# A change to a kernel

A Trainium2 kernel in raw Bass. Each change is traced through the code before it is run; then its result is given, and at the end why.

## The inputs

From the reference program:

~~~python
D_MODEL = 1024
BATCH = 1
SEQ = 1024
DEPTH = 2
DEC_BATCH = 8
DEC_SEQ = 1
PAST_LEN = 2048
PAGE_SIZE = 128
N_MIXERS = 2
HEAD_DIM = 64
RWKV_HEADS = D_MODEL // HEAD_DIM
DECAY_LORA = 64
AAA_LORA = 64
GATE_LORA = 128
N_MIX_VEC = 6
ATT_HEADS = D_MODEL // HEAD_DIM
KV_HEADS = 4
GROUP = ATT_HEADS // KV_HEADS
WINDOW = 128
ATT_BLOCK = 128
ROPE_DIM = HEAD_DIM // 4
ROPE_THETA = 500000.0
D_FF = 4 * D_MODEL
N_RWKV = (DEPTH + N_MIXERS - 1) // N_MIXERS
N_ATTN = DEPTH // N_MIXERS
NORM_EPS = 1e-6
LNX_EPS = 64e-5
N_ADA = 6
kernel_name = 'rwkv7_swa_sink_hybrid_decode_step'
~~~

The reference program's inputs, by name, type and shape:

~~~text
x_prompt: float32 [1, 1024, 1024]
x_sample: float32 [8, 1, 1024]
c_prompt: float32 [1, 1024]
c_sample: float32 [8, 1024]
state_wkv: float32 [1, 8, 16, 64, 64]
state_shift: float32 [1, 8, 1024]
cache_k: float32 [1, 8, 128, 4, 64]
cache_v: float32 [1, 8, 128, 4, 64]
norm1_g: float32 [2, 1024]
norm2_g: float32 [2, 1024]
ada_w: float32 [2, 1024, 6144]
ada_b: float32 [2, 6144]
mlp_up: float32 [2, 1024, 4096]
mlp_down: float32 [2, 4096, 1024]
final_g: float32 [1024]
rw_mix: float32 [1, 6, 1024]
rw_wr: float32 [1, 1024, 1024]
rw_wk: float32 [1, 1024, 1024]
rw_wv: float32 [1, 1024, 1024]
rw_wo: float32 [1, 1024, 1024]
rw_w0: float32 [1, 1024]
rw_w1: float32 [1, 1024, 64]
rw_w2: float32 [1, 64, 1024]
rw_a0: float32 [1, 1024]
rw_a1: float32 [1, 1024, 64]
rw_a2: float32 [1, 64, 1024]
rw_g1: float32 [1, 1024, 128]
rw_g2: float32 [1, 128, 1024]
rw_kk: float32 [1, 1024]
rw_ka: float32 [1, 1024]
rw_rk: float32 [1, 16, 64]
rw_lnx_g: float32 [1, 1024]
rw_lnx_b: float32 [1, 1024]
at_wqkv: float32 [1, 1024, 1536]
at_bqkv: float32 [1, 1536]
at_wo: float32 [1, 1024, 1024]
at_sink: float32 [1, 16]
~~~

## The kernel

This version passes the check below. Parts that the changes do not touch are left out, as marked.

~~~python
from contextlib import ExitStack, contextmanager
import numpy as np
import concourse.bass as bass
from concourse import mybir
F32 = mybir.dt.float32
F32R = mybir.dt.float32r
ALU = mybir.AluOpType
ACT = mybir.ActivationFunctionType
AX = mybir.AxisListType.X
D = 1024
DB = D // 128
SEQ = 1024
DEC = 8
NV = 1 + DEC
TOK = SEQ + DEC
NT = 3
TT = TOK // NT
# ... lines 18 to 37 left out
for _t, _rows in enumerate(PARAM_TABLES):
# ... lines 39 to 48 left out
def shape_constants():
# ... lines 50 to 73 left out
    wide = np.concatenate([start, cos, sin], 1).astype(np.float32)
    q, k = np.arange(128)[:, None], np.arange(256)[None, :]
    mask = np.where((k - 128 <= q) & (k - 128 >= q - WIN), 0, -1e30).astype(np.float32)
    return {"const_small": const, "const_wide": wide, "const_mask": mask}
# ... lines 78 to 86 left out
class Net:
# ... lines 88 to 90 left out
    def retire(self):
        if self.done:
            self.nc.clear_and_free_semaphores(self.done)
        self.done = []
@contextmanager
def stage(net):
    net.sems = []
    yield
    net.done = net.sems
def tiles(ap, n=TT):
    return ap.rearrange("p (n t) -> p n t", t=n)
def build(nc, io):
    with ExitStack() as root:
        net = Net()
        net.nc, net.io, net.done = nc, io, []
        def sb(name, shape, dt=F32):
            return root.enter_context(nc.sbuf_tensor(name, shape, dt))
        net.const = sb("const", [128, CONST_N])
        net.param = sb("param", [128, 3 * 128])
        net.mod = sb("mod", [128, 2 * N_ADA * DB, NV])
        net.csil = sb("c_silu", [128, DB, 32])
        net.gain = sb("gain", [128, 4, DB, NV])
        net.ysmp = net.gain[:, 0, :, 0:DEC]
        def scratch(name, shape):
            return nc.dram_tensor(name, shape, F32).ap()
        net.scratch = scratch
        net.x_saved = scratch("x_saved", [128, DB, TOK])
        net.hx_saved = scratch("hx_saved", [128, DB, 1 + TOK])
        net.sL, net.sA, net.sG, net.sRt, net.sAt, net.sBt, net.sKt, net.sVc, net.sBV = (
            scratch("scr_" + n, [DB, 128, TOK]) for n in ("L", "A", "G", "Rt", "At", "Bt", "Kt", "Vc", "BV"))
        net.sM = scratch("scr_M", [NCH, DB, 128, C])
        net.sT = scratch("scr_T", [NCH, DB, 128, C])
        net.sV = scratch("scr_V", [TOK, D])
        net.sYc = scratch("scr_Yc", [DB, 128, Y_PAD * C + SEQ])
        net.sSmp = scratch("scr_Smp", [5, DEC, D])
# ... lines 126 to 133 left out
        net.early = lambda q: [net.shared[:, (3 * q + i) * TT:(3 * q + i + 1) * TT] for i in range(3)]
        with ExitStack() as rwkv:
# ... lines 136 to 138 left out
            with ExitStack() as mixed:
                net.omix = mixed.enter_context(nc.sbuf_tensor("omix", [128, 48], F32))
                net.sprevH, net.sprevL = (mixed.enter_context(nc.sbuf_tensor(f"sprev{n}", [128, DB, DEC], F32R)) for n in "HL")
# ... lines 142 to 144 left out
                net.XH, net.XL = (mixed.enter_context(nc.sbuf_tensor(f"hx{n}", [128, DB, 1 + TOK], F32R)) for n in "HL")
                net.HH, net.HL = net.XH[:, :, 1:1 + TOK], net.XL[:, :, 1:1 + TOK]
                with ExitStack() as lora:
                    with ExitStack() as first:
                        net.kraw = first.enter_context(nc.sbuf_tensor("kvr_raw", [128, 2, DB, 128], F32))
                        net.kwH, net.kwL = (first.enter_context(nc.sbuf_tensor(f"kvr_w{n}", [128, 2, DB, 128], F32R)) for n in "HL")
                    net.lwH, net.lwL = (lora.enter_context(nc.sbuf_tensor(f"lora_w{n}", [128, 2, DB, LORA], F32R)) for n in "HL")
                    with ExitStack() as first:
                        net.s_lateS = nc.alloc_semaphore(name="late_shift")
                        net.X = first.enter_context(nc.sbuf_tensor("X0", [128, DB, TOK], F32))
                        net.hx = first.enter_context(nc.sbuf_tensor("hx", [128, DB, 1 + TOK], F32))
                        with stage(net):
# ... lines 157 to 160 left out
                mixed.enter_context(nc.sbuf_tensor("kvr_weights", [128, 6 * DB * 128], F32))
# ... lines 162 to 165 left out
                net.s_late, net.s_lateX = (nc.alloc_semaphore(name=n) for n in ("late", "late_X"))
# ... lines 167 to 171 left out
        net.X = sb("X", [128, DB, TOK])
        net.wH = sb("wH", [128, 2, DB, 128], F32R)
# ... lines 174 to 184 left out
            stage_last(net)
        net.retire()
        nc.all_engine_barrier()
# ... lines 188 to 193 stand in the diff
        nc = net.nc
        self.net, self.slots = net, slots
        sem = lambda name: net.semaphore(f"{tag}_{name}")
        self.ring = ctx.enter_context(nc.sbuf_tensor(f"{tag}_ring", [128, slots, self.GROUP], F32)) if ring is None else ring
        self.strips = [ctx.enter_context(nc.sbuf_tensor(f"{tag}_strip{i}", [128, 512], F32))[:] for i in range(strips)] if strip is None else [strip]
        self.acc = ctx.enter_context(nc.psum_tensor(f"{tag}_acc", [128, 512], F32)) if acc is None else acc
        self.accT = ctx.enter_context(nc.psum_tensor(f"{tag}_accT", [128, 4, 128], F32)) if accT is None else accT
        self.s_w = [sem(f"w{k}") for k in range(slots)]
        self.s_used, self.s_acc, self.s_strip, self.s_accT, self.s_mod = sem("used"), sem("acc"), sem("strip"), sem("accT"), sem("mod")
    def load_row(self, sp, g, k, layer, column):
        sp.wait_ge(self.s_used, g * DB + k + 1)
        w = self.net.io["ada_w"][layer, k * 128:(k + 1) * 128, column:column + self.GROUP]
        sp.dma_start(self.ring[:, k % self.slots, :], w).then_inc(self.s_w[k % self.slots], 16)
    def ready(self, pe, g):
        pe.wait_ge(self.s_strip, g + 1)
    def row(self, pe, g, k):
        s = k % self.slots
        pe.wait_ge(self.s_w[s], g * 16 * (DB // self.slots) + 16 * (k // self.slots + 1))
        for q in range(4):
            ins = pe.matmul(self.acc[32 * q:32 * q + 32, :], self.net.csil[:, k, :], self.ring[:, s, 512 * q:512 * q + 512], start=(k == 0), stop=(k == DB - 1), tile_position=(0, 32 * q), skip_group_check=True)
        ins.then_inc(self.s_used, 1)
    def finish(self, pe, g):
        pe.wait_ge(self.s_used, (g + 1) * DB + self.slots)
        pe.sem_inc(self.s_acc, 1)
# ... lines 218 to 224 left out
    def strips_out(self, act, g):
        act.wait_ge(self.s_acc, g + 1)
# ... lines 227 to 232 left out
def add_ada_bias(dve, net, first, n, done):
    at = PARAM_AT["ada_b"] + first
    m = net.mod[:, first:first + n, :]
    dve.tensor_tensor(m, m, net.param[:, at:at + n].unsqueeze(2).to_broadcast([128, n, NV]), ALU.add).then_inc(done, 1)
def make_gain(dve, net, slot, done):
    layer = slot // 2
    scale = mod_part(net, layer, (1, 4)[slot % 2])
    at = PARAM_AT[("norm1_g", "norm2_g")[slot % 2]] + DB * layer
    g = net.param[:, at:at + DB].unsqueeze(2).to_broadcast([128, DB, NV])
    dve.scalar_tensor_tensor(out=net.gain[:, slot], in0=scale, scalar=1.0, in1=g, op0=ALU.add, op1=ALU.mult).then_inc(done, 1)
def mod_part(net, layer, part):
    at = (layer * N_ADA + part) * DB
# ... lines 245 to 259 left out
def stage_tail(net, layer):
    nc, io = net.nc, net.io
# ... lines 262 to 266 left out
    at_unit = {what: u for u, what in enumerate(order)}
    ups = [what for what in order if what[0] == "u"]
    piece_of = {what: i for i, what in enumerate(ups)}
# ... lines 270 to 275 left out
    number = {what: w for w, what in enumerate(panels)}
    ring = [what for what in panels if what[0] != "o" and not (what[0] == "d" and what[1] >= LAST + 2) and what not in (("kv", 0), ("kv", 1))]
    ring_of = {what: r for r, what in enumerate(ring)}
    last_unit, added = {}, []
    for u, (kind, p, _) in enumerate(order):
# ... lines 281 to 284 left out
    third = [slice(t * TT, (t + 1) * TT) for t in range(NT)]
# ... lines 286 to 292 left out
    with ExitStack() as ctx:
        def sb(name, shape, dt=F32):
            return ctx.enter_context(nc.sbuf_tensor(f"t{layer}_{name}", shape, dt))
        def sem(name):
            return net.semaphore(f"t{layer}_{name}")
        def bank(name):
            return ctx.enter_context(nc.psum_tensor(f"t{layer}_{name}", [128, 512], F32))
# ... lines 300 to 308 left out
        EARLY, HERE, OWN = (DB + 2, 0, 2) if layer == 0 else (0, 2, 2)
        s_lowD = sem("lowD")
        s_high, s_low, s_done, s_add, s_smp = sem("high"), sem("low"), sem("done"), sem("add"), sem("smp")
# ... lines 312 to 314 left out
        s_xn, s_xs, s_xs2, s_aff, s_nh, s_nl = sem("xn"), sem("xs"), sem("xs2"), sem("aff"), sem("nh"), sem("nl")
# ... lines 316 to 368 left out
        def _(sp):
# ... lines 370 to 401 left out
            w = EARLY + 2 * HERE
            row = 0
            while w < len(panels):
# ... lines 405 to 412 left out
                if r in row_after:
                    if row == 0:
                        sp.wait_ge(s_nl, 3 * DB)
                    if row % DB == 0 and row:
                        sp.wait_ge(ada.s_mod, row // DB + 1)
                    ada.load_row(sp, row // DB, row % DB, 1, row // DB * Ada.GROUP)
                    row += 1
# ... lines 420 to 424 left out
            else:
                sp.wait_ge(s_nl, 3 * DB)
                sp.dma_start(fg, io["final_g"].rearrange("(a d) -> a d", a=1).to_broadcast([128, D])).then_inc(s_fg, 16)
                for i, (at, n) in enumerate(TILES):
# ... lines 429 to 434 left out
        def _(pool):
            for w, (kind, p) in enumerate(panels):
# ... lines 437 to 447 left out
                pool.tensor_tensor(low, raw_of(w), high.bitcast(F32), ALU.subtract).then_inc(s_low, 1)
# ... lines 449 to 452 left out
        def _(pe):
# ... lines 454 to 468 left out
            def freed(u):
                if order[u][0] == "u":
                    pe.wait_ge(s_relu, piece_of[order[u]] + 1)
                elif order[u][0] == "kv":
                    pe.wait_ge(s_kv, u - at_unit["kv", 0, 0] + 1)
                else:
                    pe.wait_ge(s_add, added[u])
# ... lines 476 to 545 left out
        def _(act):
            def high(w):
# ... lines 548 to 551 left out
                elif w >= 2 * HERE:
                    act.wait_ge(s_raw[w % 2], 16 * ((w - EARLY - 2 * HERE) // 2 + 1))
# ... lines 554 to 586 left out
            def normed(i, t, b):
                q = (i * NT + t) * DB + b
                x, n = xn[q % 2], TT if t < NT - 1 else PROMPT
                act.wait_ge(s_xn, q + 1)
# ... lines 591 to 627 left out
            def key_or_value(u):
# ... lines 629 to 632 left out
                act.wait_ge(s_xn, (NT + t + 1) * DB)
# ... lines 634 to 707 left out
        def _(dve):
# ... lines 709 to 732 left out
            def mean(i, t):
                n = i * NT + t
                dve.wait_ge(s_one, n + 1)
                if n:
                    dve.wait_ge(s_xn, n * DB)
# ... lines 738 to 741 left out
            def normalise(i, t, b):
# ... lines 743 to 747 left out
                dve.tensor_tensor(x, X[:, b, third[t]], rs, ALU.mult).then_inc(s_xn, 1)
                if t == NT - 1:
                    dve.wait_ge(s_xn, q + 1)
# ... lines 751 to 757 left out
            def norm_low(i, t, b):
# ... lines 759 to 761 left out
                dve.tensor_tensor(low[:, b, third[t]], xn[q % 2], high[:, b, third[t]].bitcast(F32), ALU.subtract).then_inc(s_nl, 1)
# ... lines 763 to 776 left out
            def own_low(w):
                high, low = place("o", w)
                dve.wait_ge(s_high, w + 1)
                dve.tensor_tensor(low, raw_of(w), high.bitcast(F32), ALU.subtract).then_inc(s_lowD, 1)
            def prep_low(q):
                t, b = q // DB, q % DB
                dve.wait_ge(s_ph, q + 1)
                dve.tensor_tensor(HL[:, b, third[t]], prep(q)[0], HH[:, b, third[t]].bitcast(F32), ALU.subtract).then_inc(s_pl, 1)
# ... lines 785 to 788 left out
            def low(i):
                _, p, t = ups[i]
                dve.wait_ge(s_gh, i + 1)
                dve.tensor_tensor(GL[:, p % DB, third[t]], gsq[:, i % 3, :], GH[:, p % DB, third[t]].bitcast(F32), ALU.subtract).then_inc(s_gl, 1)
# ... lines 793 to 910 left out
def stage_last(net):
    nc, io = net.nc, net.io
# ... lines 913 to 936 left out
    def lows_at(r, name, p):
        ps = rounds[r][1]
# ... lines 939 to 945 left out
    for r, (pair, ps, mid) in enumerate(rounds):
# ... lines 947 to 951 left out
        at = len(jobs)
# ... lines 953 to 971 left out
    turn, before, piece_at = {}, {}, {}
    for r, (_, ps, _) in enumerate(rounds):
# ... lines 974 to 993 left out
    with ExitStack() as ctx:
        def sb(name, shape, dt=F32):
            return ctx.enter_context(nc.sbuf_tensor(f"t1_{name}", shape, dt))
        def sem(name):
            return net.semaphore(f"t1_{name}")
        def bank(name):
            return ctx.enter_context(nc.psum_tensor(f"t1_{name}", [128, 512], F32))
# ... lines 1001 to 1013 left out
        def pieces(at, of=area):
# ... lines 1015 to 1077 left out
        s_done, s_add, s_smp, s_x = sem("done"), sem("add"), sem("smp"), [sem(f"x{q}") for q in range(4)]
        s_ph, s_pl = sem("ph"), sem("pl")
        s_sq, s_first, s_sum, s_one, s_mean, s_root, s_rs = sem("sq"), sem("first"), sem("sum"), sem("one"), sem("mean"), sem("root"), sem("rs")
        s_xn, s_xs, s_xs2, s_aff = sem("xn"), sem("xs"), sem("xs2"), sem("aff")
# ... lines 1082 to 1147 left out
        def _(pool):
            def low(w):
                pool.wait_ge(s_high, w + 1)
                high, to = slot(w)
                pool.tensor_tensor(to, raw_unit(unit_of(weights[w])), high.bitcast(F32), ALU.subtract).then_inc(s_low, 1)
            def down_low(r, i):
                low(weight_at["d", r, i])
            for m in range(2, DB):
                pool.wait_ge(s_ohigh, m - 1)
                high, to = wo_place(m)
                pool.tensor_tensor(to, panel_raw(m), high.bitcast(F32), ALU.subtract).then_inc(s_olow, 1)
            q11, q12, q21, q22, extra = (raw_unit(n) for n in range(5))
            for r, (_, _, mid) in enumerate(rounds):
                low(weight_at["p", r, "P1"])
                pool.wait_ge(s_unit[2], 16 * (r + 1))
                pool.tensor_tensor(q11, q11, q21, ALU.subtract).then_inc(s_wsum, 1)
# ... lines 1164 to 1173 left out
                pool.tensor_tensor(extra, q22, q11, ALU.subtract).then_inc(s_wsum, 1)
# ... lines 1175 to 1177 left out
                pool.tensor_tensor(q12, q12, extra, ALU.subtract).then_inc(s_wsum, 1)
# ... lines 1179 to 1191 left out
        def _(pe):
# ... lines 1193 to 1216 left out
            def product(u):
                _, r, name, p = jobs[u]
                w, n, c = weight_at["p", r, name], turn[r, p], PRODUCTS.index(name)
                ps = rounds[r][1]
                half = r < HALVES
                pe.wait_ge(s_low, w + 1)
                if name == "P1":
                    out = lead(r, p)
                    if r:
                        pe.wait_ge(s_p1, turn[before[r, p], p] + 1 if r > HALVES else turn[r, ps[0]])
                elif name == "P2":
                    out = second(r, p)
                    if r:
                        pe.wait_ge(s_r11, turn[before[r, p], p] + 1 if r > HALVES else turn[r, ps[0]])
# ... lines 1231 to 1251 left out
            def hidden(u):
                _, r, m, _, (a, z) = jobs[u]
                w, n = weight_at["d", r, m // 2], mid_bank[u]
                s, ps = r - 1, rounds[r - 1][1]
# ... lines 1256 to 1258 left out
                if n < 4:
                    pe.wait_ge((s_c21, s_c12)[n % 2], turn[s, ps[0] if n < 2 else ps[-1]] + 1)
# ... lines 1261 to 1297 left out
        def _(act):
# ... lines 1299 to 1330 left out
            def normed(q, k):
                b, n = (ORDER[k], TQ) if q < 3 else (k, PROMPT)
                x = plain_place(q, b)[:, 0:n]
                act.wait_ge(s_xn, q * DB + (k + 1 if q < 3 else k // 4 + 1))
# ... lines 1335 to 1414 left out
            for u in range(4 * DB, len(jobs)):
                what = jobs[u]
                if what[0] == "p":
                    _, r, name, p = what
                    ps = rounds[r][1]
# ... lines 1420 to 1422 left out
                    if name == "P6" and p == ps[0]:
                        at, end = mids[r]
                        act.wait_ge(s_done, end if end > at else 4 * DB)
                        for x in ps:
# ... lines 1427 to 1440 left out
                    if p == ps[-1]:
# ... lines 1442 to 1453 left out
        def _(dve):
# ... lines 1455 to 1479 left out
            def normalise(q, k):
# ... lines 1481 to 1484 left out
                dve.tensor_tensor(plain_place(q, b), X[:, b, quarter[q]], rs[q % 2], ALU.mult).then_inc(s_xn, 1)
            def token_sum(n):
# ... lines 1487 to 1491 left out
                if j == 0:
                    ins = dve.tensor_tensor(t1, t3, b11, ALU.subtract)
                elif j == 1:
                    ins = dve.tensor_tensor(t3, b22, t3, ALU.subtract)
                elif j == 2:
                    dve.wait_ge(s_t, n - 1)
                    ins = dve.tensor_tensor(t2, b22, t1, ALU.subtract)
                else:
                    dve.wait_ge(s_t, n)
                    ins = dve.tensor_tensor(t4, b21, t2, ALU.subtract)
                ins.then_inc(s_t, 1)
            def combined_low(n):
# ... lines 1504 to 1507 left out
                dve.tensor_tensor(low, combined(0, c, i, 1, area32), high.bitcast(F32), ALU.subtract).then_inc(s_cl, 1)
            def fill(r, x, n=0):
# ... lines 1510 to 1513 left out
                if what[:4] == "norm":
# ... lines 1515 to 1517 left out
                    dve.tensor_tensor(norm_place(g), X[:, 4 * g:4 * g + 4, quarter[3]], rs[1].unsqueeze(1).to_broadcast([128, 4, TQ]), ALU.mult).then_inc(s_xn, 1)
                elif what == "gain":
                    for g in range(2):
                        y = norm_place(g)[:, :, PROMPT:TQ]
                        dve.wait_ge(s_xn, 3 * DB + g + 1)
# ... lines 1523 to 1528 left out
                elif what == "T1":
                    dve.wait_ge(s_aff, 4 * DB)
                    dve.wait_ge(s_xs2, 2)
                    dve.tensor_tensor(t1, t3, b11, ALU.subtract).then_inc(s_t, 1)
                elif what == "T3":
                    dve.tensor_tensor(t3, b22, t3, ALU.subtract).then_inc(s_t, 1)
                elif what == "T2":
                    dve.wait_ge(s_t, 17)
                    dve.tensor_tensor(t2, b22, t1, ALU.subtract).then_inc(s_t, 1)
                elif what == "T4":
                    dve.wait_ge(s_t, 19)
                    dve.tensor_tensor(t4, b21, t2, ALU.subtract).then_inc(s_t, 1)
                else:
# ... lines 1542 to 1545 left out
                    dve.tensor_tensor(low, combined4(1, c, 1, area32), high.bitcast(F32), ALU.subtract).then_inc(s_cl, 1)
            def prepared_low(q, b):
                dve.wait_ge(s_ph, q * DB + b + 1)
                dve.tensor_tensor(prepared_place(q, b, 1), X[:, b, quarter[q]], prepared_place(q, b, 0).bitcast(F32), ALU.subtract).then_inc(s_pl, 1)
            def piece_low(r, p, quad):
                k, q = int(quad[0]) - 1, 2 * p + int(quad[1]) - 1
                dve.wait_ge(s_gh, piece_at[r, p, quad] + 1)
                dve.tensor_tensor(G[1][:, k, quarter[q]], tile_of(r, p, quad), G[0][:, k, quarter[q]].bitcast(F32), ALU.subtract).then_inc(s_gl, 1)
# ... lines 1554 to 1583 left out
            def tile_out(i):
# ... lines 1585 to 1597 left out
                for h in range(2):
                    c = slice(512 * h, 512 * h + 512)
# ... lines 1600 to 1627 left out
            for u in range(4 * DB, len(jobs)):
                what = jobs[u]
                if what[0] == "p":
                    _, r, name, p = what
                    ps = rounds[r][1]
# ... lines 1633 to 1647 left out
                    if p == ps[-1]:
# ... lines 1649 to 1662 left out
def row(scratch, b):
    return scratch[bass.ds(b, 1)].rearrange("a p t -> p (a t)")
class Tally:
# ... lines 1666 to 1668 left out
        ins.then_inc(self.sem, 1)
        self.n += 1
        return self.n
    def need(self, n):
# ... lines 1673 to 1678 stand in the diff
    with ExitStack() as ctx:
        def sb(name, shape, dt=F32):
            return ctx.enter_context(nc.sbuf_tensor(f"f_{name}", shape, dt))
        def sem(name):
            return net.semaphore(f"f_{name}")
        param_rows, junk = sb("param_rows", [128, 3, 128]), sb("junk", [128, D])
        cur, prev, rows = sb("cur", [128, DB, LORA]), sb("prev", [128, DB, LORA]), sb("shift_rows", [NV, D])
# ... lines 1686 to 1693 stand in the diff
        s_zero, s_sig, s_sil, s_csil = sem("zero"), sem("sig"), sem("sil"), sem("csil")
        s_tp, s_free, s_freeA = sem("tp"), sem("free"), sem("freeA")
        s_ss, s_ms, s_root, s_inv, s_diag, s_wide = sem("ss"), sem("ms"), sem("root"), sem("inv"), sem("diag"), sem("wide")
        s_omix, s_wp, s_wc, s_wh, s_wl, s_sph, s_spl = sem("omix"), sem("wp"), sem("wc"), sem("wh"), sem("wl"), sem("sph"), sem("spl")
        s_xn, s_pad0, s_gain, s_smp, s_hA, s_hD, s_hi, s_lo, s_pad = sem("xn"), sem("pad0"), sem("gain"), sem("smp"), sem("hA"), sem("hD"), sem("hi"), sem("lo"), sem("pad")
        s_last, s_lastc, s_out, s_hxs = sem("last"), sem("lastc"), sem("out"), sem("hxs")
# ... lines 1700 to 1715 left out
        def _(sp):
# ... lines 1717 to 1720 left out
            for t, table in enumerate(PARAM_TABLES):
                for name, n in table:
                    at = PARAM_AT[name] - 128 * t
                    ap = io[name]
                    ap = ap.rearrange({1: "(r p) -> r p", 2: "a (r p) -> (a r) p", 3: "a b (r p) -> (a b r) p"}[len(ap.shape)], p=128) if name != "rw_rk" else ap.rearrange("a (b h) d -> (a b) (h d)", h=2)
# ... lines 1726 to 1734 stand in the diff
            sp.wait_ge(s_pad0, 1)
            for b in range(DB):
                made(sp, b)
                sp.dma_start(net.hx_saved[:, b], hx[:, b]).then_inc(s_hxs, 16)
            sp.wait_ge(s_lastc, 2)
            sp.dma_start(io["out_shift_prompt"].rearrange("a b d -> (a b) d"), rows[0:1, :]).then_inc(net.s_lateS, 16)
            sp.dma_start(io["out_shift_sample"].rearrange("a b d -> (a b) d"), rows[1:NV, :]).then_inc(net.s_lateS, 16)
            sp.wait_ge(s_out, 16)
# ... lines 1743 to 1748 stand in the diff
                    pool.wait_ge(s_wc, 1)
                pool.tensor_tensor(net.lwL[:, 1 - i], x[:], net.lwH[:, 1 - i].bitcast(F32), ALU.subtract).then_inc(s_wl, 1)
        @block.tensor
        def _(pe):
# ... lines 1753 to 1780 left out
            def spread(h):
                pe.wait_ge(s_diag, h + 1)
                for i in range(4):
                    ins = pe.matmul(wide[:, h, 128 * i:128 * i + 128], ones, diag[:, 4 * h + i, :], start=True, stop=True, skip_group_check=True)
                if h:
                    ins = pe.matmul(wide[:, 2, 0:DEC], ones[0:DEC, :], diag[0:DEC, DB, 0:DEC], start=True, stop=True, skip_group_check=True)
                ins.then_inc(s_wide, 1)
            def row(k):
                if k == 0:
                    pe.wait_ge(s_csil, 1)
                    ada.ready(pe, 0)
                ada.row(pe, 0, k)
            pe.sem_inc(ada.s_used, ada.slots)
            pe.wait_ge(s_const, 16)
            for what in turns:
                turn(what)
                if what in (3, 4):
                    row(what - 3)
                if what == 5:
                    row(2)
# ... lines 1801 to 1819 stand in the diff
                act.wait_ge(s_ms, h + 1)
                c = slice(4 * h, 4 + 5 * h)
                act.activation(rs[:, c], rs[:, c], ACT.Sqrt).then_inc(s_root, 1)
# ... lines 1823 to 1836 left out
            for t in range(DB):
# ... lines 1838 to 1840 left out
                if t == 0:
                    act.wait_ge(s_free, SHIFT + 1)
                    act.activation(net.sprevH[:], net.sprev[:], ACT.Copy).then_inc(s_sph, 1)
# ... lines 1844 to 1848 left out
            act.wait_ge(s_wp, 3)
            act.activation(net.lwH[:, 1], prev[:], ACT.Copy).then_inc(s_wh, 1)
            act.wait_ge(s_wc, 1)
            act.activation(net.lwH[:, 0], cur[:], ACT.Copy).then_inc(s_wh, 1)
# ... lines 1853 to 1855 left out
            act.wait_ge(s_xn, 3)
            for b in range(0, DB, 2):
                affine(b)
                if b == 0:
                    act.wait_ge(s_pad0, 1)
                    for x in (net.XH, net.XL):
                        act.activation(x[:, :, 0:1], hx[:, :, 0:1], ACT.Copy).then_inc(s_pad, 1)
# ... lines 1863 to 1867 left out
            act.wait_ge(s_pad, 2)
        @block.vector
        def _(dve):
            def freed(what):
                n = turns.index(what)
                bank = tp[n % 2]
                dve.wait_ge(s_tp, n + 1)
                if what == "c":
                    dve.tensor_copy(csil[:, :, 0:NV], bank[:, :, 0:NV]).then_inc(s_csil, 1)
                    dve.wait_ge(s_csil, 1)
                    dve.sem_inc(s_free, 1)
                elif what == "xs":
                    dve.tensor_copy(X[:, :, SEQ:TOK], bank[:, :, 0:DEC]).then_inc(s_free, 1)
                elif what == "shift":
                    dve.tensor_copy(net.sprev[:], bank[:, :, 0:DEC]).then_inc(s_free, 1)
                elif what == "param":
                    dve.tensor_copy(net.param[:].rearrange("p (t n) -> p t n", t=3), bank[:, 0:3, :]).then_inc(s_free, 1)
                else:
                    dve.tensor_copy(X[:, 0:4, what * 128:(what + 1) * 128], bank[:, 0:4, :]).then_inc(s_free, 1)
            def mean(h):
                dve.wait_ge(s_ss, 5 + 4 * h)
                c = slice(4 * h, 4 + 5 * h)
                dve.tensor_scalar(rs[:, c], ss[:, c], 1.0 / D, EPS, ALU.mult, ALU.add).then_inc(s_ms, 1)
            def inverse(h):
                c = slice(4 * h, 4 + 5 * h)
# ... lines 1893 to 1896 left out
                dve.tensor_tensor(diag[:, c, :], ident.unsqueeze(1).to_broadcast([128, n, 128]), rs[:, c].unsqueeze(2).to_broadcast([128, n, 128]), ALU.mult).then_inc(s_diag, 1)
            def normal(h):
                t = slice(512 * h, 512 * h + 512)
# ... lines 1900 to 1902 left out
                dve.tensor_tensor(hx[:, :, 1 + 512 * h:513 + 512 * h], X[:, :, t], wide[:, h, :].unsqueeze(1).to_broadcast([128, DB, 512]), ALU.mult).then_inc(s_xn, 1)
            def affine(b):
                dve.tensor_scalar(h_of(b), h_of(b), gain[:, b, 0:1], shift[:, b, 0:1], ALU.mult, ALU.add).then_inc(s_hD, 1)
            def low(b):
                dve.wait_ge(s_hi, b + 1)
                dve.tensor_tensor(net.HL[:, b, :], hx[:, b, 1:1 + TOK], net.HH[:, b, :].bitcast(F32), ALU.subtract).then_inc(s_lo, 1)
# ... lines 1909 to 1916 left out
            for what in ("c", "xs", "shift", 0):
                freed(what)
            dve.wait_ge(s_sph, 1)
            dve.tensor_tensor(net.sprevL[:], net.sprev[:], net.sprevH[:].bitcast(F32), ALU.subtract).then_inc(s_spl, 1)
            freed(1)
            freed("param")
            at = PARAM_AT["rw_mix"]
            dve.wait_ge(s_free, PARAM + 1)
            dve.tensor_scalar(net.omix[:], net.param[:, at:at + 48], -1.0, 1.0, ALU.mult, ALU.add).then_inc(s_omix, 1)
            for t in (2, 3):
                freed(t)
# ... lines 1928 to 1943 stand in the diff
            dve.tensor_tensor(hx[:, :, 1 + SEQ:1 + TOK], X[:, :, SEQ:TOK], wide[:, 2, 0:DEC].unsqueeze(1).to_broadcast([128, DB, DEC]), ALU.mult).then_inc(s_xn, 1)
            dve.wait_ge(s_sil, 1)
            dve.memset(hx[:, :, 0:1], 0.0).then_inc(s_pad0, 1)
# ... lines 1947 to 1951 left out
            dve.wait_ge(s_xn, 3)
# ... lines 1953 to 1965 left out
            dve.wait_ge(s_lo, DB)
            dve.wait_ge(s_spl, 1)
class Blend:
    def __init__(self, net, ctx, tag, which, places):
        nc = net.nc
        self.net, self.which, self.places = net, which, places
        sem = lambda name: net.semaphore(f"{tag}_{name}")
        self.hx = ctx.enter_context(nc.sbuf_tensor(f"{tag}_hx", [128, 2, 1 + TOK], F32))
        self.s_hx = [sem("hx0"), sem("hx1")]
        self.s_hm, self.s_xm, self.s_hi, self.s_lo = sem("hm"), sem("xm"), sem("hi"), sem("lo")
    def col(self, table, q):
        at = DB * self.which[q // DB] + q % DB
# ... lines 1978 to 1987 left out
        at = PARAM_AT["rw_mix"]
# ... lines 1989 to 1995 left out
    def low(self, dve, q):
        dve.wait_ge(self.s_hi, q + 1)
        dve.tensor_tensor(self.net.HL[:, q % DB, :], self.places[q], self.net.HH[:, q % DB, :].bitcast(F32), ALU.subtract).then_inc(self.s_lo, 1)
def stage_loras(net):
    nc, io = net.nc, net.io
    with ExitStack() as ctx:
        def sb(name, shape, dt=F32):
            return ctx.enter_context(nc.sbuf_tensor(f"lora_{name}", shape, dt))
        def sem(name):
            return net.semaphore(f"lora_{name}")
        xm = sb("xm", [128, 4, TOK])
        w2, g2 = sb("w2", [128, D]), sb("g2", [128, D])
# ... lines 2008 to 2015 stand in the diff
        s_pw, s_ow, s_pa, s_oa, s_pg, s_oga, s_ogd = sem("pw"), sem("ow"), sem("pa"), sem("oa"), sem("pg"), sem("oga"), sem("ogd")
        s_cum, s_mod = sem("cum"), sem("mod")
        s_kraw, s_khigh, s_klow = [sem("kraw0"), sem("kraw1")], sem("khigh"), sem("klow")
# ... lines 2019 to 2022 left out
        def bank_w(q):
            return ps[:, q % 2, 0:TT]
        def bank_a(q):
            return ps[:, 2, 0:TT] if q % 2 else pt[1][:, 0:TT]
        def bank_g(q):
            return ps[:, q % 3, 0:TT]
        @block.sync
        def _(sp):
# ... lines 2031 to 2039 left out
            sp.wait_ge(s_acc, 2 * NT)
# ... lines 2041 to 2047 left out
        def _(pool):
# ... lines 2049 to 2056 left out
            for b in range(DB - 2):
# ... lines 2058 to 2061 left out
                if b in (4, 5):
                    p = b - 4
                    pool.wait_ge(s_khigh, p + 1)
                    pool.tensor_tensor(net.kwL[:, p], net.kraw[:, p], net.kwH[:, p].bitcast(F32), ALU.subtract).then_inc(s_klow, 1)
            pool.wait_ge(s_klow, 2)
            for st, n in ((s_stL, DB // 2), (s_stA, DB // 2), (s_stG, DB // 2 - 1)):
                for s in range(2):
                    pool.wait_ge(st[s], 16 * n)
# ... lines 2070 to 2098 stand in the diff
                for n in range(NT):
                    q, t = b * NT + n, slice(n * TT, (n + 1) * TT)
                    if q >= 2:
                        pe.wait_ge(s_ow, q - 1)
                    pe.matmul(bank_w(q), w2[0:64, b * 128:(b + 1) * 128], inner[0:64, t], start=True, stop=True).then_inc(s_pw, 1)
                    if q >= 2:
                        pe.wait_ge(s_oa, q - 1)
# ... lines 2106 to 2122 stand in the diff
                if k >= 2:
                    ada.row(pe, 1, k - 2)
                if k >= 1:
                    second(k - 1)
            ada.row(pe, 1, DB - 2)
            second(DB - 1)
            ada.row(pe, 1, DB - 1)
# ... lines 2130 to 2145 left out
        def _(act):
            def outs(b):
                s = b % 2
                w0, a0 = (net.param[:, PARAM_AT[n] + b:PARAM_AT[n] + b + 1] for n in ("rw_w0", "rw_a0"))
                for n in range(NT):
                    q, t = b * NT + n, slice(n * TT, (n + 1) * TT)
# ... lines 2152 to 2161 left out
            for n in range(NT):
                act.wait_ge(s_acc, n + 1)
                act.activation(inner[64:128, n * TT:(n + 1) * TT], ps[64:128, n, 0:TT], ACT.Copy).then_inc(s_in, 1)
            for n in range(NT):
                act.activation(inner[0:64, n * TT:(n + 1) * TT], ps[0:64, n, 0:TT], ACT.Tanh).then_inc(s_in, 1)
# ... lines 2167 to 2169 left out
            for b in range(DB):
# ... lines 2171 to 2174 left out
                if b in (2, 3):
                    act.wait_ge(blend.s_lo, b - 1)
                    blend.keep(act, b + 4)
            for n in range(NT):
                act.wait_ge(s_acc, NT + n + 1)
# ... lines 2180 to 2182 left out
            for b in range(DB):
                q = b * NT
                act.wait_ge(s_pg, q + 1)
                if b < 2:
                    act.wait_ge(blend.s_lo, DB)
# ... lines 2188 to 2230 left out
def stage_kvr(net):
    nc, io = net.nc, net.io
    NP = 3 * DB
    V0, R0 = DB, 2 * DB
    with ExitStack() as ctx:
        def sb(name, shape, dt=F32):
            return ctx.enter_context(nc.sbuf_tensor(f"kvr_{name}", shape, dt))
# ... lines 2238 to 2257 left out
        late = carve(9280, TOK, 3)
        rL, rK, rV = carve(R_AT, TOK, 2), carve(R_AT + 2 * TOK, TOK, 2), carve(R_AT + 4 * TOK, TOK, 2)
        blend = Blend(net, ctx, "kvrb", [3, 0], base + [ahead[:, i, :] for i in range(5)] + base + [late[:, i, :] for i in range(3)] + [rV[:, i, :] for i in range(2)])
        acc = ctx.enter_context(nc.psum_tensor("kvr_acc", [128, NT, 512], F32))
        ps = ctx.enter_context(nc.psum_tensor("kvr_ps", [128, NT, 512], F32))
        pM = ctx.enter_context(nc.psum_tensor("kvr_pM", [128, NCH, C], F32))
# ... lines 2264 to 2266 left out
        s_high, s_low, s_done, s_free, s_freeR, s_used = sem("high"), sem("low"), sem("done"), sem("free"), sem("freeR"), sem("used")
# ... lines 2268 to 2273 left out
        s_z, s_diag, s_T11 = sem("z"), sem("diag"), sem("T11")
# ... lines 2275 to 2278 left out
        s_dv, s_pre, s_cols = sem("dv"), sem("pre"), sem("cols")
# ... lines 2280 to 2291 left out
        def _(sp):
# ... lines 2293 to 2322 left out
            def store_tok(q):
                sp.wait_ge(s_tev, 3 * q + 3)
                cols = net.sV[:, q * 128:q * 128 + 128]
                sp.dma_start(cols[0:SEQ].rearrange("(q p) c -> p q c", p=128), tok).then_inc(s_vst, 16)
                sp.dma_start(cols[SEQ:TOK], stok).then_inc(s_stokst, 16)
# ... lines 2328 to 2350 left out
            def first_chunks(i):
                if i == 0:
                    sp.wait_ge(blend.s_lo, 2 * DB)
# ... lines 2354 to 2358 left out
                if i < 4:
                    c, n = i // 2, i % 2
                    for h in range(2):
                        r, x, src = slice(64 * h, 64 * h + 64), slice(64 * (n ^ h), 64 * (n ^ h) + 64), (net.sBt, net.sKt)[n]
# ... lines 2363 to 2367 left out
            def store_X(j):
                sp.wait_ge(s_Xev, 2 * j + 2)
                for h in range(2):
                    r = slice(64 * h, 64 * h + 32)
# ... lines 2372 to 2377 left out
            for p in range(NP):
# ... lines 2379 to 2404 left out
                if p in (14, 18):
                    g = (p - 14) // 4
                    sp.wait_ge(s_diag, g + 1)
                    sp.dma_start(by_row(net.sT)[g], ZX[:, g, 0:C * C]).then_inc(s_zst[g], 16)
                if p == 14:
                    for q in range(2):
                        sp.wait_ge(blend.s_lo, DB)
# ... lines 2412 to 2415 left out
                if p == 16:
                    for q in range(2):
                        sp.wait_ge(blend.s_lo, 2 * DB - 1 + q)
# ... lines 2419 to 2441 left out
        def _(pool):
            pool.sem_inc(s_low, 2)
            pool.wait_ge(net.s_lateG, 32)
            for p in range(2, NP):
# ... lines 2446 to 2452 left out
                pool.tensor_tensor(wL[:, p % 2], raw[:, p % 2], wH[:, p % 2].bitcast(F32), ALU.subtract).then_inc(s_low, 1)
        @block.tensor
        def _(pe):
# ... lines 2456 to 2473 left out
            def turn(q):
# ... lines 2475 to 2486 left out
                pe.transpose(ps[0:DEC, 2, 0:128], v[:, s, SEQ:TOK], ident).then_inc(s_t, 1)
            def sums(q):
# ... lines 2489 to 2492 left out
                for n in range(NT):
                    if q:
                        pe.wait_ge(s_bv, (q - 1) * NT + n + 1)
                    pe.matmul(ps[:, n, 0:TT], headsum, rK[:, s, n * TT:(n + 1) * TT], start=True, stop=True).then_inc(s_hs, 1)
# ... lines 2497 to 2545 left out
            def freed(p, n):
                if p == 0:
                    return
                pe.wait_ge(*((s_free, (p - 1) * NT + n + 1) if p <= R0 else (s_freeR, (p - R0 - 1) * NT + n + 1)))
# ... lines 2550 to 2561 left out
            def by_block(p):
# ... lines 2563 to 2565 left out
                for b in range(DB):
                    if p % DB == 0:
                        pe.wait_ge(blend.s_lo, (p // DB - 1) * DB + b + 1)
                    last = b == DB - 1
# ... lines 2570 to 2586 left out
        def _(act):
# ... lines 2588 to 2633 left out
            def turned(q):
# ... lines 2635 to 2641 left out
                act.activation(stok, ps[0:DEC, 2, 0:128], ACT.Copy).then_inc(s_tev, 1)
# ... lines 2643 to 2716 left out
        def _(dve):
# ... lines 2718 to 2724 left out
            def chain_a(q):
# ... lines 2726 to 2741 left out
                dve.tensor_scalar(tiles(sq), ps[:, :, 0:TT], 1e-24, float(2 ** 20), ALU.max, ALU.mult).then_inc(s_m, 1)
# ... lines 2743 to 2765 left out
            def forward(g, aside, lows=None, first=None):
# ... lines 2767 to 2785 left out
                dve.memset(ZX[:, g, 0:C * C:C + 1], 1.0).then_inc(s_diag, 1)
# ... lines 2787 to 2812 left out
            def bonus(q):
                s = q % 2
                dve.wait_ge(s_rV[s], 16 * (q // 2 + 1))
                for n in range(NT):
                    t = slice(n * TT, (n + 1) * TT)
                    dve.wait_ge(s_hs, q * NT + n + 1)
                    dve.tensor_tensor(rV[:, s, t], ps[:, n, 0:TT], rV[:, s, t], ALU.mult).then_inc(s_bv, 1)
# ... lines 2820 to 2843 left out
class Samples:
    ROWS = HD // NCH
    LINKS = 9
    def __init__(self, net, ctx):
        nc = net.nc
        self.net = net
        def sb(name, shape):
            return ctx.enter_context(nc.sbuf_tensor(f"step_{name}", shape, F32))
# ... lines 2852 to 2865 left out
    def spread(self, act, banks):
        act.dma_start(self.vec[:, 5, :], self.net.sV[SEQ:TOK].rearrange("s (h d) -> (s h) d", d=HD)).then_inc(self.s_vec, 16)
        for n in range(2):
            act.wait_ge(self.s_t, n + 1)
            act.activation(self.rows[:, n * 512:n * 512 + 512].rearrange("s (q c) -> s q c", q=4), banks[n][0:5 * DEC], ACT.Copy).then_inc(self.s_tev, 1)
        act.wait_ge(self.s_tev, 2)
        act.dma_start(self.net.sSmp.rearrange("i s c -> (i s) c"), self.rows[:]).then_inc(self.s_rows, 16)
# ... lines 2873 to 2934 left out
def stage_scan(net):
    nc, io = net.nc, net.io
    Q = DB // 2
    BODY = 4
    with ExitStack() as ctx:
        def sb(name, shape, dt=F32):
            return ctx.enter_context(nc.sbuf_tensor(f"c_{name}", shape, dt))
# ... lines 2942 to 2983 left out
        at = lambda h: slice(64 * h, 64 * h + 64)
# ... lines 2985 to 3281 left out
def stage_attention(net):
    nc, io = net.nc, net.io
# ... lines 3284 to 3287 left out
    with ExitStack() as ctx:
        def sb(name, shape, dt=F32):
            return ctx.enter_context(nc.sbuf_tensor(f"a_{name}", shape, dt))
# ... lines 3291 to 3323 left out
        at = PARAM_AT["at_bqkv"]
# ... lines 3325 to 3745 left out
    arrays, io = {}, {}
# ... lines 3747 to 3749 left out
        io[name] = nc.dram_tensor(f"in_{name}", a.shape, F32, kind="ExternalInput").ap()
# ... lines 3751 to 3757 left out
    arrays, io = layout(nc, inputs)
# ... lines 3759 to 3761 left out
~~~

## The check

Each version is built for the chip and then run in the instruction-level simulator with its race detector on. The run must end, and the outputs must be finite and agree with the reference within bounds. A version can fail by a data race, a semaphore race, a deadlock, NaN or inf, wrong values, a read of memory that it has not written, or a refusal by the build. The simulator fills memory that was never written with NaN and refuses most reads of bytes that still belong to an earlier tile.

## Change 1, to the kernel above

~~~diff
--- before.py
+++ after.py
@@ -188,6 +188,7 @@
 def c_(net, name):
     at = CONST_AT[name]
     return net.const[:, at:at + dict(CONST_COLS)[name]]
+EARLY = 4
 class Ada:
     GROUP = 2048
     def __init__(self, net, ctx, tag, slots=4, strips=1, strip=None, ring=None, acc=None, accT=None):
@@ -1673,6 +1674,30 @@
         self.eng.wait_ge(self.sem, n)
 LORA = 256
 LORA_AT = {"w": (0, 64, 1), "a": (64, 64, 4), "g": (128, 128, 5)}
+def lora_products(net, pe, out, cols, k, done):
+    c = slice(cols, cols + 128)
+    def present():
+        for i, x in enumerate((net.XH, net.XL, net.XH)):
+            w = (net.lwL if i == 2 else net.lwH)[:, 0, k, c]
+            last = k == DB - 1 and i == 2
+            for n in range(NT):
+                ins = pe.matmul(out[:, n, 0:TT], w, x[:, k, 1 + n * TT:1 + n * TT + TT], start=(k == 0 and i == 0), stop=last, skip_group_check=True)
+                if last:
+                    ins.then_inc(done, 1)
+        return ins
+    def past():
+        for i, (x, y) in enumerate(((net.XH, net.sprevH), (net.XL, net.sprevL), (net.XH, net.sprevH))):
+            w = (net.lwL if i == 2 else net.lwH)[:, 1, k, c]
+            for n in range(NT):
+                m = TT if n < NT - 1 else TT - DEC
+                pe.matmul(out[:, n, 0:m], w, x[:, k, n * TT:n * TT + m], start=False, stop=False, skip_group_check=True)
+            ins = pe.matmul(out[:, NT - 1, TT - DEC:TT], w, y[:, k, :], start=False, stop=False, skip_group_check=True)
+        return ins
+    if k == 0:
+        present()
+        return past()
+    past()
+    return present()
 def stage_front(net):
     nc, io = net.nc, net.io
     X, hx = net.X, net.hx
@@ -1686,8 +1711,8 @@
         ss, rs, diag = sb("ss", [128, DB + 1]), sb("rs", [128, DB + 1]), sb("diag", [128, DB + 1, 128])
         crow, csig, xsrow = hx[0:NV, 0, 0:D], hx[0:NV, 1, 0:D], hx[0:DEC, 2, 0:D]
         csil, xrow = net.csil, net.xrow
+        wide = ctx.enter_context(nc.psum_tensor("f_wide", [128, NT, 512], F32))
         tp = [ctx.enter_context(nc.psum_tensor(f"f_tp{i}", [128, DB, 128], F32)) for i in range(2)]
-        wide = ctx.enter_context(nc.psum_tensor("f_wide", [128, NT, 512], F32))
         ada = Ada(net, ctx, "ada0", ring=net.first_ring, accT=tp[0][:, 0:4, :])
         s_const, s_param, s_c, s_xs, s_shift, s_w = sem("const"), sem("param"), sem("c"), sem("xs"), sem("shift"), sem("w")
         s_x = [sem(f"x{t}") for t in range(DB)]
@@ -1726,9 +1751,6 @@
                     sp.dma_start(param_rows[at:at + n, t, :], ap).then_inc(s_param, 16)
             for k in range(DB):
                 ada.load_row(sp, 0, k, 0, 0)
-                if k == 3:
-                    for name, (at, n, _) in LORA_AT.items():
-                        sp.dma_start(cur[:, :, at:at + n], io[f"rw_{name}1"][0].rearrange("(k p) m -> p k m", p=128)).then_inc(s_w, 16)
             sp.wait_ge(s_free, turn_of[DB - 1] + 1)
             sp.wait_ge(s_freeA, DB)
             sp.dma_start(net.x_saved, X[:]).then_inc(s_out, 16)
@@ -1743,6 +1765,9 @@
             sp.wait_ge(s_hxs, 16 * DB)
         @block.gpsimd
         def _(pool):
+            for name, (at, n, _) in LORA_AT.items():
+                pool.dma_start(cur[:, :, at:at + n], io[f"rw_{name}1"][0].rearrange("(k p) m -> p k m", p=128)).then_inc(s_w, 16)
+            pool.wait_ge(s_diag, 2)
             for i, x in enumerate((prev, cur)):
                 pool.wait_ge(s_wh, i + 1)
                 if i:
@@ -1801,19 +1826,28 @@
                     spread(0)
                 if what in (6, 7):
                     row(what - 3)
+            spread(1)
             row(5)
-            spread(1)
             row(6)
             row(7)
             ada.finish(pe, 0)
             pe.wait_ge(s_free, len(turns))
             ada.turn(pe, 0)
             pe.wait_ge(s_freeA, DB)
-            for n in range(2):
+            def last_rows(n):
                 for q in range(4):
                     made(pe, 4 * n + q)
                     ins = pe.transpose(tp[1][0:NV, 4 * n + q, :], hx[:, 4 * n + q, SEQ:SEQ + NV], ident)
                 ins.then_inc(s_last, 1)
+            pe.wait_ge(s_xn, 3)
+            pe.wait_ge(s_pad, 2)
+            pe.wait_ge(s_spl, 1)
+            pe.wait_ge(s_wl, 2)
+            for k in range(EARLY):
+                pe.wait_ge(s_lo, k + 1)
+                lora_products(net, pe, wide, 0, k, None)
+                if k in (1, 2):
+                    last_rows(k - 1)
         @block.scalar
         def _(act):
             def root(h):
@@ -1928,16 +1962,16 @@
             mean(0)
             freed(4)
             inverse(0)
-            for t in (5, 6):
-                freed(t)
+            freed(5)
             dve.wait_ge(s_w, 48)
             for name, (at, n, which) in LORA_AT.items():
                 mix = net.param[:, PARAM_AT["rw_mix"] + DB * which:PARAM_AT["rw_mix"] + DB * which + DB].unsqueeze(2).to_broadcast([128, DB, n])
                 dve.tensor_tensor(prev[:, :, at:at + n], cur[:, :, at:at + n], mix, ALU.mult).then_inc(s_wp, 1)
+            freed(6)
+            dve.wait_ge(s_wp, 3)
+            dve.tensor_tensor(cur[:], cur[:], prev[:], ALU.subtract).then_inc(s_wc, 1)
             freed(7)
             mean(1)
-            dve.wait_ge(s_wp, 3)
-            dve.tensor_tensor(cur[:], cur[:], prev[:], ALU.subtract).then_inc(s_wc, 1)
             inverse(1)
             normal(0)
             normal(1)
@@ -2008,8 +2042,8 @@
         inner, innerg = sb("inner", [128, TOK]), sb("innerg", [128, TOK])
         ow, cum, oa, og, start = sb("ow", [128, 2, TOK]), sb("cum", [128, 2, TOK]), sb("oa", [128, 2, TOK]), sb("og", [128, 2, TOK]), sb("start", [128, TOK])
         blend = Blend(net, ctx, "lorab", [2], [xm[:, b, :] for b in range(4)] + [og[:, b, :] for b in range(2)] + [xm[:, b, :] for b in range(2)])
+        ps = ctx.enter_context(nc.psum_tensor("lora_ps", [128, NT, 512], F32))
         acc = ctx.enter_context(nc.psum_tensor("lora_accg", [128, NT, 512], F32))
-        ps = ctx.enter_context(nc.psum_tensor("lora_ps", [128, NT, 512], F32))
         pt = [ctx.enter_context(nc.psum_tensor(f"lora_pt{i}", [128, 512], F32)) for i in range(2)]
         ada = Ada(net, ctx, "ada1", slots=2, strips=2, acc=pt[0], accT=acc[:, 0, :].rearrange("p (r c) -> p r c", r=4))
         s_w2, s_acc, s_in, s_used = sem("w2"), sem("acc"), sem("inner"), sem("used")
@@ -2070,29 +2104,7 @@
         @block.tensor
         def _(pe):
             def first(out, cols, k):
-                c = slice(cols, cols + 128)
-                def present():
-                    for i, x in enumerate((net.XH, net.XL, net.XH)):
-                        w = (net.lwL if i == 2 else net.lwH)[:, 0, k, c]
-                        last = k == DB - 1 and i == 2
-                        for n in range(NT):
-                            ins = pe.matmul(out[:, n, 0:TT], w, x[:, k, 1 + n * TT:1 + n * TT + TT], start=(k == 0 and i == 0), stop=last, skip_group_check=True)
-                            if last:
-                                ins.then_inc(s_acc, 1)
-                    return ins
-                def past():
-                    for i, (x, y) in enumerate(((net.XH, net.sprevH), (net.XL, net.sprevL), (net.XH, net.sprevH))):
-                        w = (net.lwL if i == 2 else net.lwH)[:, 1, k, c]
-                        for n in range(NT):
-                            m = TT if n < NT - 1 else TT - DEC
-                            pe.matmul(out[:, n, 0:m], w, x[:, k, n * TT:n * TT + m], start=False, stop=False, skip_group_check=True)
-                        ins = pe.matmul(out[:, NT - 1, TT - DEC:TT], w, y[:, k, :], start=False, stop=False, skip_group_check=True)
-                    return ins
-                if k == 0:
-                    present()
-                    return past()
-                past()
-                return present()
+                return lora_products(net, pe, out, cols, k, s_acc)
             def second(b):
                 pe.wait_ge(s_w2, 64)
                 pe.wait_ge(s_in, 2 * NT)
@@ -2106,17 +2118,21 @@
                     pe.matmul(bank_a(q), w2[64:128, b * 128:(b + 1) * 128], inner[64:128, t], start=True, stop=True, tile_position=(64, 0)).then_inc(s_pa, 1)
             pe.sem_inc(ada.s_used, ada.slots)
             ada.ready(pe, 0)
-            for k in range(DB):
+            for k in range(EARLY, DB):
                 first(ps, 0, k)
-                if k >= 2:
-                    ada.row(pe, 0, k - 2)
+                if k > EARLY:
+                    ada.row(pe, 0, k - EARLY - 1)
+            late = DB - EARLY - 1
             for k in range(DB):
                 ins = first(acc, 128, k)
                 if k < DB - 1:
                     ins.then_inc(s_used, 1)
                 if k == 0:
-                    ada.row(pe, 0, DB - 2)
-                    ada.row(pe, 0, DB - 1)
+                    for x in range(late, late + 2):
+                        ada.row(pe, 0, x)
+                if k == 1:
+                    for x in range(late + 2, DB):
+                        ada.row(pe, 0, x)
                     ada.finish(pe, 0)
                 if k == 2:
                     ada.ready(pe, 1)
~~~

### Trace

1. Hunks in order.
- Module name `EARLY = 4`.
- New function `lora_products(net, pe, out, cols, k, done)`, the former body of `first`.
- Front: `wide` is allocated before `tp`, so PSUM banks shift.
- Front sync: the three `cur` loads (`s_w`) leave sp.
- Front gpsimd: these loads are issued there, followed by `pool.wait_ge(s_diag, 2)`.
- Front tensor: `spread(1)` moves ahead of `row(5)`. Waits on `s_xn`, `s_pad`, `s_spl`, `s_wl` and `s_lo` are added. Products k = 0..3 go into `wide`, with `last_rows` after k = 1 and k = 2.
- Front vector: the `prev` and `cur` mixes move among `freed(5)`, `freed(6)` and `freed(7)`.
- Loras: `ps` is allocated before `acc`; `first` calls the helper; the first loop starts at 4; ada rows are renumbered.

2. Name. `stage_tail` assigns its own `EARLY, HERE, OWN`, so that function sees a local. Nothing printed in `stage_front` or `stage_loras` assigns `EARLY`, so both read 4.

3. PSUM map. In the front, `wide` is [128, 3, 512] F32, 3 banks, then two `tp` of 8*128*4 = 4096 B, 2 banks each, then Ada's `acc`, 1 bank. That is 3+4+1 = 8. With `wide` first it takes banks 0-2, `tp[0]` 3-4, `tp[1]` 5-6, acc 7. In the loras, `ps` takes 0-2, `acc` 3-5, `pt` 6 and 7, again 8. Are partial sums in `wide` at the address of `ps`? Both are the first PSUM allocation of their stage, and no printed outer code allocates PSUM. They coincide.

4. Do the partial sums survive? After k = 3 the front's PE issues nothing more, and `ada.turn` earlier wrote `tp[0]`. In the loras, PE begins with k = 4 into `ps`. Ada rows write `pt[0]`, bank 6, and `accT` is in `acc`, bank 3. Nothing printed writes banks 0-2 before `s_acc` reaches 3.

5. Flags. At k = 0, i = 0, `start=True` goes once to each bank n = 0, 1, 2 over all 128 output partitions. Later matmuls use start=False. `past` with n = 2 writes 0:TT-8, then TT-8:TT from `sprev`, both on already set bits. At k = 4 in the loras `start` is false, so it adds. At k = 7, i = 2 `last` is true and `s_acc` gets 3 increments, the count ACT waits for. In the front `last` is never true for k < 4, so `done=None` is never used.

6. First overwrite of `wide`. DVE's three normalisations read `wide[:, 0]`, `[:, 1]` and `[:, 2]`, each incrementing `s_xn`; `pe.wait_ge(s_xn, 3)` covers all of them. No bank conflict.

7. Operands of the front products. `lwH` and `lwL`: pool waits `s_wh` i+1, then increments `s_wl`; at `s_wl` 2 all four halves exist. `sprevL` follows `s_sph`, so `s_spl` 1 covers both sprevs. Column 0 of XH and XL: two activations increment `s_pad`, awaited at 2. Row k: `low(k)` waits `s_hi` k+1, reads HH and increments `s_lo`; PE waits k+1. This needs `low` in order of b; the calls are in left-out lines, but the wait index `b + 1` fits ascending order. Dtypes are F32R throughout, the same views as before.

8. `cur` load on gpsimd. It is a plain F32 copy, three DMAs of 16 each, so `dve.wait_ge(s_w, 48)` needs all of them. The partition dimension is first on the SBUF side and runs are 64 or 128 contiguous elements. Nothing printed touches `cur` before. No other increment of `s_w` remains. DVE cannot pass its wait on a partial sum, since 48 is the total.

9. DVE order. The `prev` multiply needs `net.param`, awaited earlier by `s_free, PARAM + 1`. `cur - prev` waits `s_wp` 3; ACT reads `prev` meanwhile, a read beside a read. ACT copies `cur` only after `s_wc` 1. Does the wait on `s_w` hold up something that the load needs? The gpsimd DMAs come before any pool wait, so no. PE's turns 6 and 7 need `freed(4)` and `freed(5)` for their banks; neither depends on the mixes in a cycle.

10. Pool's `s_diag` 2. It comes from `inverse(1)`, which needs mean, root and `s_ss`, none of which printed lines tie to `s_wl`. PE reaches its `s_wl` wait after `spread(1)`, and DVE's `inverse(1)` does not wait for it. No cycle.

11. `spread(1)` before `row(5)`. It needs `s_diag` 2. Rows 5..7 and `finish` used to come partly after it: ACT's `strips_out` waits `s_acc`, which always came after `spread(1)`, so ACT cannot have placed it before the root. Ring loads of sp: row 5 needs `s_used` ≥ 6, that is 4 credits plus 2 rows, long met.

12. Position of `last_rows`. Formerly both came before anything that reads low parts. Now `last_rows(0)` comes after `s_lo` 2, and `last_rows(1)` after `s_lo` 3. If the engine that copies `s_last` results waited on them ahead of `low(0..2)` or of the high copies, PE and that engine would wait forever. The copies that increment `s_lastc` are in left-out lines of ACT or DVE; this cannot be closed. sp waits `s_lastc` after all `hx_saved` stores, which suggests a late place. `made(pe, 4..7)` depends on affine, not on `s_last`. The index arithmetic gives n = 0 and 1, with `s_last` incremented twice as before.

13. Bank use of `tp[1]`: `s_free` full and `s_freeA` DB were already awaited before `last_rows`; unchanged.

14. End of front. Products k = 3 carry no increment. Their outputs are touched next by PE matmuls, and the Trainium skill says matmuls start and complete in program order. ACT reads `ps` after the final increments. Their SBUF inputs XH, XL, `lw` and `sprev` live outside the stage. Blend writes `HL`/`HH` later; the `s_used` increments come on the `acc` products, later in PE order still. Hidden lines hold blend's own waits, unchanged.

15. Loras' ada rows. First loop, k = 4..7: rows at k = 5, 6, 7 are 0, 1, 2. `late` = 3. At k = 0: 3, 4. At k = 1: 5, 6, 7, then `finish`. Each row occurs once, ascending, and acc starts at row 0. Row waits with 2 slots: row 7, slot 1, needs 16*4 = 64; four loads of that slot. `finish` waits 8+2 = 10, which is reached. `ada.ready(pe, 1)` at k = 2 waits `s_strip` 2, produced by ACT after `s_acc`; `finish` at k = 1 still precedes it, and the `s_used` increments for k = 0, 1, 2 precede that wait too. Every row is later than before relative to the products.

16. Weighing. Banks, flags, operand waits and row counts agree. The riskiest new access is the start=True product into `wide`, closed by `pe.wait_ge(s_xn, 3)`, together with the carry of sums into `lora_ps`, closed by both being first allocations. The open point is step 12, a possible deadlock in unseen lines. The forecast is a pass.

Verdict before the run: it passes the check (chance of passing: 79 in 100).

### Result

The version read memory that it had not written, or went out of bounds.

~~~text
RuntimeError: Attempt to read data for psum tensor lora_ps (id: 5) accessed memory that's potentially conflicting with
  - f_wide (line 1714, 
~~~

## Trying a fix

The message says that a read of the PSUM tensor `lora_ps` meets bytes belonging to `f_wide`; line 1714 is the changed front's allocation of `wide`, and the text is cut after it. With `wide` and `ps` each first in its stage, both take banks 0-2. The front writes products k = 0 to 3 into `f_wide`, whose context then closes. The loras allocate a separate `lora_ps` and start at k = 4 with `start` false, so the first matmul has to add to what the earlier tensor wrote. `for k in range(EARLY, DB):` sets this off: before it, k = 0 wrote `ps` with `start=True`. The address is right, but ownership is not. One repair is one tensor living across both stages. The `lora` context, which already holds `lwH` and `lwL`, supplies that and keeps the early products.

~~~diff
--- before.py
+++ after.py
@@ -146,4 +146,5 @@
                 net.HH, net.HL = net.XH[:, :, 1:1 + TOK], net.XL[:, :, 1:1 + TOK]
                 with ExitStack() as lora:
+                    net.sums = lora.enter_context(nc.psum_tensor("early_sums", [128, NT, 512], F32))
                     with ExitStack() as first:
                         net.kraw = first.enter_context(nc.sbuf_tensor("kvr_raw", [128, 2, DB, 128], F32))
@@ -1712,5 +1713,5 @@
         crow, csig, xsrow = hx[0:NV, 0, 0:D], hx[0:NV, 1, 0:D], hx[0:DEC, 2, 0:D]
         csil, xrow = net.csil, net.xrow
-        wide = ctx.enter_context(nc.psum_tensor("f_wide", [128, NT, 512], F32))
+        wide = net.sums
         tp = [ctx.enter_context(nc.psum_tensor(f"f_tp{i}", [128, DB, 128], F32)) for i in range(2)]
         ada = Ada(net, ctx, "ada0", ring=net.first_ring, accT=tp[0][:, 0:4, :])
@@ -2043,5 +2044,5 @@
         ow, cum, oa, og, start = sb("ow", [128, 2, TOK]), sb("cum", [128, 2, TOK]), sb("oa", [128, 2, TOK]), sb("og", [128, 2, TOK]), sb("start", [128, TOK])
         blend = Blend(net, ctx, "lorab", [2], [xm[:, b, :] for b in range(4)] + [og[:, b, :] for b in range(2)] + [xm[:, b, :] for b in range(2)])
-        ps = ctx.enter_context(nc.psum_tensor("lora_ps", [128, NT, 512], F32))
+        ps = net.sums
         acc = ctx.enter_context(nc.psum_tensor("lora_accg", [128, NT, 512], F32))
         pt = [ctx.enter_context(nc.psum_tensor(f"lora_pt{i}", [128, 512], F32)) for i in range(2)]
~~~

The partial sums and later products now name one live tensor, so no byte changes owner between k = 3 and k = 4. Both stages still total 8 banks: 3+4+1 in the front and 3+3+2 in the loras. The context likely closes before `stage_kvr`, as the indentation of `kvr_weights` suggests; otherwise that stage could run out of PSUM. The late `last_rows` could still hide a deadlock in left-out copies, but a pass is more likely. Chance of passing: 84 in 100.

The patched version passed the check.

The run confirms that one tensor held over both stages ends the refused read. It says nothing of silicon, as the patched version was not run on a chip. The patch ends the ownership complaint and adds no wait: by the printed allocations the matmuls, their flags and banks 0-2 stay as they were, so it quiets the check and mends nothing that a chip would likely meet. It gives up no part of the change: products k = 0 to 3 stay in the front. That the `lora` context spans both stages rested on left-out lines, as did its likely close before `stage_kvr`; the pass bears out the first.

## Why change 1 failed

The rule that decides comes from the check as stated: it refuses most reads of bytes that still belong to an earlier tile, whatever address the two share. Before the change, the loras' own k = 0 product opened each bank of `ps` with `start=True`, so no sum crossed a tensor's end.

The trace in hindsight. Step 16 went wrong, and step 4, whose facts hold, left the deciding question unasked. Step 3 ended "They coincide", which is true of the addresses, but step 4 then asked only whether banks 0-2 keep their data and bits. That is the chip's rule, and the check has a further one about ownership. The printed code showed two tensors, each entered in its stage's own `ctx`. Step 5 even noted that `start` is false at k = 4 and took it only as correct accumulation. Step 16 named the carry of sums into `lora_ps` beside the riskiest access and closed it with "both being first allocations", which is the very overlap that the checker objects to.

Step 12 left open a deadlock around `last_rows`. The patched version keeps those calls where the change put them and passes, so that order does not deadlock in the simulator. In step 15, "Every row is later than before" holds for the rows of group 0 only; the rows of group 1 keep their places among the products, which had no part in the failure.

To carry over. When a change carries data from one stage to another by giving two separately allocated tensors the same address, check under which name the bytes were written before the first read: this simulator tracks ownership by tensor, even where the PSUM contents and has_written bits would survive on the chip.
